# A change to a kernel

A Trainium2 kernel in raw Bass. Each change is traced through the code before it is run; then its result is given, and at the end why.

## The inputs

From the reference program:

~~~python
D_MODEL = 1024
BATCH = 1
SEQ = 256
DEPTH = 2
BLOCK = 128
EPS = 1e-6
NEG = -1e30
MLA_HEADS = 8
MLA_Q_RANK = 256
MLA_KV_RANK = 128
MLA_NOPE = 64
MLA_ROPE = 32
MLA_V = 64
MLA_WIDTH = MLA_HEADS * MLA_V
ROPE_THETA = 10000.0
SWA_HEADS = 8
SWA_KV_HEADS = 2
SWA_GROUP = SWA_HEADS // SWA_KV_HEADS
SWA_HEAD_DIM = 64
SWA_WINDOW = 128
SWA_WIDTH = SWA_HEADS * SWA_HEAD_DIM
SWA_KV_WIDTH = SWA_KV_HEADS * SWA_HEAD_DIM
DIFF_HEADS = 4
DIFF_HEAD_DIM = 64
DIFF_WIDTH = DIFF_HEADS * 2 * DIFF_HEAD_DIM
REL_BUCKETS = 32
REL_MAX_DIST = 128
REL_HEADS = SWA_HEADS + DIFF_HEADS
N_BRANCH = 3
IN_SPLITS = (MLA_Q_RANK, MLA_KV_RANK, MLA_ROPE, MLA_WIDTH,
             SWA_WIDTH, SWA_KV_WIDTH, SWA_KV_WIDTH, SWA_WIDTH,
             DIFF_WIDTH, DIFF_WIDTH, DIFF_WIDTH, DIFF_WIDTH,
             N_BRANCH * D_MODEL)
IN_COLS = sum(IN_SPLITS)
DEPTH_2 = 1
GRID_W = 64
CTX_LEN = 256
NA_HEAD_DIM = 64
N_NA_HEADS = (D_MODEL // 2) // NA_HEAD_DIM
NA_WIN_H = 8
NA_WIN_W = 16
def setup_inputs(seed=0):
    out = dict(first_inputs(seed))
    for name, value in second_inputs(seed + 1).items():
        if name != "x":
            out[name + "_2"] = value
    return out
def setup_inputs(seed=0):
    import zlib
    import numpy as np
    out = dict(_drawn_inputs(seed))
    spreads = {}
    factors = {'g_q': 2.696, 'sink': 8.0, 'g_post2_2': 4.34, 'na_rpb_2': 7.704}
    for name, (base, spread) in spreads.items():
        noise = np.random.default_rng([zlib.crc32(name.encode()), seed]).standard_normal(out[name].shape)
        drawn = base * np.exp(spread * noise) if base else spread * noise
        out[name] = jnp.asarray(drawn.astype(out[name].dtype))
    for name, factor in factors.items():
        out[name] = (out[name] * factor).astype(out[name].dtype)
    return out
~~~

## The kernel

This version passes the check below. Parts that the changes do not touch are left out, as marked.

~~~python
from contextlib import ExitStack
import math
import numpy as np
import concourse.bass as bass
from concourse import mybir
ALU = mybir.AluOpType
ACT = mybir.ActivationFunctionType
F32 = mybir.dt.float32
U32 = mybir.dt.uint32
AX_X = mybir.AxisListType.X
P = 128
D = 1024
S = 256
KT = D // P
TT = S // P
LAYERS = 2
EPS = 1e-6
# ... lines 18 to 23 left out
IN_COLS = _o
MLA_H, NOPE, ROPE, VD = 8, 64, 32, 64
# ... lines 26 to 31 stand in the diff
def layer_loads():
    loads = []
# ... lines 34 to 64 left out
    jobs = []
# ... lines 66 to 106 left out
JOB_OF = {}
# ... lines 108 to 117 left out
TURN = {}
# ... lines 119 to 133 left out
    part = (np.ceil(work / work[-1] * parts - 1e-9) - 1).astype(int)
# ... lines 135 to 146 left out
    kind, h, _ = UNITS[u]
# ... lines 148 to 168 left out
def shape_constants():
    parts, later = {}, {}
# ... lines 171 to 176 left out
    first = np.zeros((P, 1), np.float32)
# ... lines 178 to 196 left out
        later[name] = np.concatenate([head, head]).astype(np.float32)
# ... lines 198 to 200 left out
    later["high"] = (block & (i[:, None] >= i[None, :])).astype(np.float32)
    reset = np.ones((P, 512), np.float32)
    reset[:, 0] = 0.0
# ... lines 204 to 215 stand in the diff
    _o = 0
    for _k, _v in shape_constants()[_set].items():
# ... lines 218 to 246 left out
class Signal:
    def __init__(self, sem, per=0, base=0):
        self.sem, self.per, self.base, self.l, self.n = sem, per, base, 0, 0
    def enter(self, l):
        self.l, self.n = l, 0
    def at(self, l, k):
        assert not isinstance(l, int) or l * self.per + k + self.base > 0, "a wait that has nothing to wait for"
        assert isinstance(l, int) or k + self.base > 0, "a wait that may be against zero"
        return l * self.per + k + self.base
    def up(self):
        self.n += 1
        return 1
    def last(self):
        return self.at(self.l, self.n)
# ... lines 261 to 289 left out
def second_jobs():
    jobs = [("cT", i, ()) for i in range(4)]
# ... lines 292 to 302 left out
    out_load = n
# ... lines 304 to 318 left out
    for h in range(HG_H):
        jobs.append(("kvc", h, ()))
        jobs += [("kv", 2 * h + d, ()) for d in range(2)]
        if h + 1 < HG_H:
# ... lines 323 to 331 stand in the diff
LAST2 = {i: n for n, j in enumerate(JOBS2) for i in j[2]}
# ... lines 333 to 339 left out
def fill2(t):
# ... lines 341 to 347 stand in the diff
GROUP = P // CAP
MROW = FF
# ... lines 350 to 352 left out
        for kt in range(8):
# ... lines 354 to 364 left out
    for n, (_, kind, i) in enumerate(loads):
# ... lines 366 to 371 left out
def blocks_kernel(nc, A, out):
    scr_t5 = nc.dram_tensor("t5_rows", (12, 32, REL), F32, kind="Internal").ap()
    scr_na = nc.dram_tensor("na_rows", (120, 4096), F32, kind="Internal").ap()
    with ExitStack() as ctx:
        arena = ctx.enter_context(nc.sbuf_tensor("arena", [P, 53200], F32))
        psum = ctx.enter_context(nc.psum_tensor("banks", [P, 8, 512], F32))
        def sem(name):
            return ctx.enter_context(nc.semaphore(name))
        mark = [0]
        def take(n, at=None):
# ... lines 382 to 396 left out
        G1 = take(D)
# ... lines 398 to 401 left out
        b2 = mark[0]
# ... lines 403 to 412 left out
        bias = take(12 * BAND)
        e0 = mark[0]
        E = take(3 * 512)
        pT = take(2 * 512)
        th = take(2 * 512)
        cact = take(8 * 32)
        mrow = take(2 * 512)
        lv = take(NLV)
        cst2 = arena[:, 53200 - NCONST[1]:53200]
        def C(name):
            later, a, b = CONST[name]
            return (cst2 if later else cst)[:, a:b]
# ... lines 425 to 430 left out
        def view(t, a, b):
            return t.rearrange("p (a b) -> p a b", a=a, b=b)
        ident, ones = C("ident"), C("ones")
        xv, xnv = view(x, 2, D), view(xn, 2, D)
# ... lines 435 to 446 left out
        ss, ms, rs = small[:, 0:2], small[:, 2:4], small[:, 4:6]
        AB = small[:, 8:40]
# ... lines 449 to 454 left out
        s4 = small[:, 78:82]
# ... lines 456 to 462 left out
        sm2 = take(160, at=b2 + 14848 - 162)
        AB1 = [sm2[:, 64:80], sm2[:, 80:96]]
        cxv, hcTv = view(cx, 2, D), view(hcT, 8, S)
        css, cms, crs = sm2[:, 0:2], sm2[:, 2:4], sm2[:, 4:6]
        bank = [psum[:, i, :] for i in range(BANKS)]
        SB = [psum[:, 3, :], psum[:, 4, :]]
        TB, OB, MB = psum[:, 5, :], psum[:, 6, :], psum[:, 7, :]
        OBv = view(OB, 2, S)
        ring_full = [sem(f"ring_full{i}") for i in range(RING)]
        job_done = Signal(sem("product_done"), NJOB)
# ... lines 473 to 483 left out
        ysq, yms, yrs = (Signal(sem(n), k) for n, k in (("output_squares", 4), ("output_mean_square", 2), ("output_root", 2)))
        xup, xsq, xmq, xrt = (Signal(sem(n), 2) for n in ("x_updated", "x_squares", "x_mean_square", "x_root"))
        cxq, cxm, cxr, cx_ready, cx_own = (Signal(sem(n)) for n in (
            "context_squares", "context_mean_square", "context_root", "context_normalised", "context_step"))
# ... lines 488 to 524 left out
        def made(l, j):
            return (l + 1) * NJOB + j + 1
        def reader(j):
            return bank_read[j % BANKS].sem
        def free(l, j):
            return bank_read[j % BANKS].at(l, j // BANKS)
        def taken(l, j):
            return bank_read[j % BANKS].at(l, j // BANKS + 1)
# ... lines 533 to 1268 left out
        def at(a, n):
            return arena[:, a:a + n]
# ... lines 1271 to 1282 left out
        vna = take2(2048)
# ... lines 1284 to 1291 left out
        Kb2, CS2 = [vna, xn], [nab[:, 2048:4096], at(e0, 2048)]
        KD = [nab[:, 0:1024], nab[:, 1024:2048]]
# ... lines 1294 to 1300 stand in the diff
        mixv = view(mix, 8, S)
        hT3v = view(hT3, 8, S)
        vnav, Vnv, GHv = view(vna, 4, 512), view(Vn, 4, 512), view(GH, 2, 512)
# ... lines 1304 to 1309 left out
        HGv = view(HG, 2, 512)
# ... lines 1311 to 1321 stand in the diff
        sq2, ms2, rs2 = Signal(sem("squares_2")), Signal(sem("mean_square_2")), Signal(sem("inverse_root_2"))
        xn2 = Signal(sem("normalised_2"))
        cols2 = Signal(sem("modulation_columns_2"))
# ... lines 1325 to 1331 left out
        vz = Signal(sem("block_values_zeroed"))
# ... lines 1333 to 1339 stand in the diff
        @block.sync
        def _(sp):
            for i, (name, r, k, c0, w) in enumerate(LOADS2):
                if i < RING:
                    sp.wait_ge(job_done.sem, made(L2 - 1, LAST_USER[i - RING + NLOAD]))
                elif i - RING in OWN_GATE:
                    half_read = gate_read if OWN_GATE[i - RING] == 1 else gate_sum
                    sp.wait_ge(half_read.sem, half_read.at(L2, 2))
# ... lines 1348 to 1353 left out
                src = (dram(name, LAYERS, r, k, c0, w) if name == "mods_now" else
# ... lines 1355 to 1357 left out
        def _(pe):
# ... lines 1359 to 1365 left out
            def job(j, quarters=WHOLE):
# ... lines 1367 to 1380 left out
                elif kind in ("gate2", "gate3"):
                    pe.wait_ge(gate_sum.sem, gate_sum.at(L2, n + (1 if kind == "gate2" else 3)))
                    acc = mrow2 if kind == "gate2" else acc2
                    mm = pe.matmul(b, C("ones"), acc[:, 512 * n:512 * n + 512], start=True, stop=True)
                elif kind == "xT2":
                    t, hf = divmod(n, 2)
# ... lines 1387 to 1402 stand in the diff
                        for i in range(4):
                            jj = JOB2["cT" if kind == "tkc" else "xT2", i]
                            pe.wait_ge(reader(jj), taken(L2, jj))
# ... lines 1406 to 1412 left out
                elif kind in ("rq", "rk"):
                    src = qT2 if kind == "rq" else rawk
# ... lines 1415 to 1433 left out
                elif kind == "kvc":
                    for d in range(2):
                        pe.wait_ge(reader(JOB2["kkT", 2 * n + d]), taken(L2, JOB2["kkT", 2 * n + d]))
# ... lines 1437 to 1439 left out
                elif kind == "oT":
                    pe.wait_ge(hg2.sem, hg2.at(0, 2))
                    for i in range(2):
                        for t in range(2):
# ... lines 1444 to 1450 stand in the diff
                        pe.wait_ge(or2.sem, or2.at(0, 4))
                    for kt in range(8):
                        mm = pe.matmul(b, mixv[:, kt, t * P:t * P + P], slot(loads[kt // 4])[:, kt % 4, :],
# ... lines 1454 to 1531 left out
            for h in range(HG_H + 1):
# ... lines 1533 to 1546 left out
                if h < HG_H:
                    if h + 1 < HG_H:
                        for d in range(2):
# ... lines 1550 to 1557 stand in the diff
                act.wait_ge(job_done.sem, made(L2, j))
                nc.scalar.activation(outp, inp, func, **kw).then_inc(reader(j), 1)
            def modulated(kind, i, dst, ab):
                j = JOB2[kind, i]
                b = bank2(j)
                act.wait_ge(job_done.sem, made(L2, j))
                nc.scalar.activation(dst[:, 2 * i, :], b[:, 0:S], ACT.Identity, bias=ab[:, 2 * i:2 * i + 1],
                                     scale=ab[:, 8 + 2 * i:9 + 2 * i])
                nc.scalar.activation(dst[:, 2 * i + 1, :], b[:, S:2 * S], ACT.Identity, bias=ab[:, 2 * i + 1:2 * i + 2],
                                     scale=ab[:, 9 + 2 * i:10 + 2 * i]).then_inc(reader(j), 1)
# ... lines 1568 to 1570 left out
            for t in range(2):
                j = JOB2["xT2", 2 * t]
                act.wait_ge(job_done.sem, made(L2, j))
                for i in range(4):
                    ins = nc.scalar.activation(hTv[:, i, t * P:t * P + P], bank2(j)[:, i * P:i * P + P], ACT.Identity,
                                               bias=AB1[0][:, i:i + 1], scale=AB1[0][:, 8 + i:9 + i])
# ... lines 1577 to 1625 left out
            for h in range(HG_H + 1):
                if h >= 1:
# ... lines 1628 to 1631 left out
                    nc.scalar.copy(SXv[(h - 1) % 2][:, :, 0, :], view(bank2(j)[:, 0:S], 2, P)).then_inc(reader(j), 1)
                if h < HG_H:
                    for d in range(2):
                        j = JOB2["kkT", 2 * h + d]
                        act.wait_ge(job_done.sem, made(L2, j))
                        if h >= 2:
# ... lines 1638 to 1643 stand in the diff
                        if kind == "mod":
                            j = JOB2[kind, n]
                            out_job(j, mrow2[:, 512 * (n % 2):512 * (n % 2) + 512], bank2(j))
                if h == 3:
# ... lines 1648 to 1675 stand in the diff
            pool.wait_ge(cst2_in, 16)
            for t in range(2):
                for rq in range(2):
                    for h in range(NA_H):
                        src = bass.AP(tensor=scr_na.tensor, offset=(h * 15 + 7 - 2 * t - rq) * 4096,
                                      ap=[[64, 64], [4096, 4], [1, 64]])
                        pool.dma_start(nabv[64 * rq:64 * rq + 64, t, h, :].rearrange("p (a b) -> p a b", a=4), src).then_inc(nab_in, 16)
# ... lines 1683 to 1685 left out
            for n in range(4):
                pool.wait_ge(reader(JOB2["ih", n]), taken(L2, JOB2["ih", n]))
# ... lines 1688 to 1692 left out
            pool.wait_ge(ms2.sem, ms2.at(0, 1))
# ... lines 1694 to 1702 stand in the diff
            nc.vector.tensor_tensor(lb[:, 16:20], l0, l1, ALU.max).then_inc(own2.sem, own2.up())
# ... lines 1704 to 1882 left out
            dve.wait_ge(reader(JOB2["modT2", 2]), taken(L2, JOB2["modT2", 2]))
            dve.wait_ge(reader(JOB2["modT2", 3]), taken(L2, JOB2["modT2", 3]))
            nc.vector.tensor_tensor(AB2[:, 0:8], mcv[:, 0:8, 1], V("bsh2"), ALU.add)
# ... lines 1886 to 1891 stand in the diff
                dve.wait_ge(sq2.sem, sq2.at(0, 1 + t))
                nc.vector.tensor_reduce(msn[:, 4 * t:4 * t + 4], view(th[:, 512 * t:512 * t + 512], 4, P), AX_X, ALU.add).then_inc(own2.sem, own2.up())
                dve.wait_ge(own2.sem, own2.last())
                nc.vector.tensor_scalar(msn[:, 4 * t:4 * t + 4], msn[:, 4 * t:4 * t + 4], 1.0 / P, EPS, ALU.mult, ALU.add).then_inc(ms2.sem, ms2.up())
            for t in range(2):
                dve.wait_ge(rs2.sem, rs2.at(0, 1 + t))
                nc.vector.tensor_scalar(rsn[:, 4 * t:4 * t + 4], rsn[:, 4 * t:4 * t + 4], 0.5, None, ALU.mult).then_inc(own2.sem, own2.up())
                dve.wait_ge(own2.sem, own2.last())
                for h in range(4):
                    a = slice(h * P, h * P + P)
# ... lines 1902 to 1960 stand in the diff
        xs_ready, hid_ready, gt_ready, yv_ready = (Signal(sem(n)) for n in (
            "gathered_ready", "hidden_ready", "scatter_ready", "y_copied_vector"))
        tha_ready, ht_ready, ya_ready = (Signal(sem(n)) for n in ("expert_tanh", "hidden_copied", "y_copied_scalar"))
        own3 = Signal(sem("vector_step_3"))
# ... lines 1965 to 1969 left out
        def _(sp):
            for n, (e, kind, i) in enumerate(MLOADS):
                if n == 0:
                    sp.wait_ge(in2.sem, in2.at(0, 2 * HG_H))
                elif n == 6:
                    sp.wait_ge(job_done.sem, made(L2, JOB2["oT", 1]))
# ... lines 1976 to 1984 stand in the diff
                if kind == "down":
                    w_ = A["w_down_2"][0, e]
                    if i < 10:
                        hf, i2 = divmod(i, 5)
                        r0 = hf * HALF + 2 * P * i2
                        sp.dma_start(mslot[s_][:, 0:2 * D], w_[r0:r0 + 2 * P, :].rearrange("(p k) c -> p (k c)", k=2)).then_inc(moe_full[s_], 16)
# ... lines 1991 to 1994 left out
                else:
                    src = A["w_gate_2" if kind == "gate" else "w_up_2"][0, e, P * i:P * i + P, :]
                    sp.dma_start(mslot[s_], src).then_inc(moe_full[s_], 16)
            for t in range(2):
                for c in range(2):
                    a = slice(512 * c, 512 * c + 512)
                    sp.wait_ge(fin_x.sem, fin_x.at(0, 2 * t + c + 1))
                    sp.dma_start(out[0, t * P:t * P + P, a], xv[:, t, a]).then_inc(out_done, 16)
# ... lines 2003 to 2027 stand in the diff
                        pe.wait_ge(copied.sem, copied.at(0, GROUP * q))
# ... lines 2029 to 2037 stand in the diff
                return mslot[n % MRING]
            def scatter(e):
                pe.wait_ge(ya_ready.sem, ya_ready.at(0, e + 1))
                pe.wait_ge(yv_ready.sem, yv_ready.at(0, e + 1))
                pe.wait_ge(gt_ready.sem, gt_ready.at(0, e + 1))
                for t in range(2):
                    for c in range(2):
                        mm = pe.matmul(acc[2 * t + c], GT[:, e % 2, t * P:t * P + P], Y[:, 512 * c:512 * c + 512],
                                       start=e == 0, stop=e == NE - 1, skip_group_check=True)
                        if e == NE - 1:
                            mm.then_inc(tile_done.sem, tile_done.up())
                if e < NE - 1:
# ... lines 2050 to 2055 stand in the diff
                    c = slice(j // 2 * 2 * P + j % 2, j // 2 * 2 * P + j % 2 + 2 * P - 1, 2) if j < 10 else slice(LAST, HALF)
                    b = (j - 4 * pc) * P
                    mm = pe.transpose(MB[:, b:b + 64], hid[0:64, c], ident[0:64, 0:64])
                mm.then_inc(tt_done.sem, tt_done.up())
            for e in range(NE):
# ... lines 2061 to 2071 stand in the diff
                            c = (g % 2) * HALF + c0
                            w_ = min(w, FF - 64 - c)
# ... lines 2074 to 2081 left out
                            mm.then_inc(gu_done.sem, gu_done.up())
                    if kt < 7:
# ... lines 2084 to 2089 stand in the diff
                for pr in range(5):
                    tiles = []
                    for i in (2 * pr, 2 * pr + 1):
                        hf, i2 = divmod(i, 5)
# ... lines 2094 to 2109 left out
                                   start=False, stop=True)
                mm.then_inc(dn_done.sem, dn_done.up())
# ... lines 2112 to 2123 stand in the diff
                    nc.scalar.activation(hid[0:64, c0:c0 + w], bank[pc][0:64, 0:w], ACT.Tanh, scale=0.5).then_inc(tha_ready.sem, tha_ready.up())
                for pc, (c0, w) in enumerate(PIECE):
                    act.wait_ge(tt_done.sem, tt_done.at(0, 3 * e + pc + 1))
# ... lines 2127 to 2133 left out
                    ins.then_inc(ht_ready.sem, ht_ready.up())
                act.wait_ge(dn_done.sem, dn_done.at(0, e + 1))
# ... lines 2136 to 2142 stand in the diff
        @block.gpsimd
        def _(pool):
            for t in range(2):
                pool.wait_ge(fin_m.sem, fin_m.at(0, t + 1))
# ... lines 2147 to 2189 stand in the diff
                    for i in range(2):
# ... lines 2191 to 2203 stand in the diff
                    nc.vector.scalar_tensor_tensor(h_, h_, 1.0, bank[pc][0:64, 0:w], ALU.add, ALU.mult).then_inc(own3.sem, own3.up())
                    dve.wait_ge(own3.sem, own3.last())
# ... lines 2206 to 2271 left out
~~~

## The check

Each version is built for the chip and then run in the instruction-level simulator with its race detector on. The run must end, and the outputs must be finite and agree with the reference within bounds. A version can fail by a data race, a semaphore race, a deadlock, NaN or inf, wrong values, a read of memory that it has not written, or a refusal by the build. The simulator fills memory that was never written with NaN and refuses most reads of bytes that still belong to an earlier tile. The race detector takes semaphore waits and drains, with what follows from them, as order. Queue order serves between TensorE's matmuls and transposes, except in the row-tile case below; on another engine it does not order a compute instruction's write after an earlier compute instruction's read, whatever the distance. It also counts as data races, when nothing orders them, two engines on one PSUM bank and 32-partition quadrant, reads included; two matmuls from different row tiles of one tiling mode into one bank and quadrant; and two Pool instructions in which different Q7 cores both read or both write the same 16 partitions, the cores being counted from each operand's start partition. A wait on an engine's compute instruction covers its earlier compute instructions. Most reads of SBUF or PSUM bytes last written under another tensor's name are refused, padding included.

## Change 1, to the kernel above

~~~diff
--- before.py
+++ after.py
@@ -26,6 +26,7 @@
 QK = NOPE + ROPE
 BAND = 3 * P
 REL = 512
+NE, CAP, FF = 16, 32, 2752
 SLOT = 4 * 512
 RING = 6
 MRING = 13
@@ -204,12 +205,8 @@
     reset[:, S::32] = 0.0
     later["reset"] = reset
     later["turn"] = np.stack([1 - i % 2, i % 2], 1).astype(np.float32)
-    later["tok"] = np.stack([i, i + P], 1).astype(np.float32)
-    later["iota"] = np.broadcast_to(np.arange(S, dtype=np.float32), (P, S))
-    spread = np.zeros((P, 16, 32), np.float32)
-    for e in range(16):
-        spread[e, e] = 1.0
-    later["spread"] = spread.reshape(P, 512)
+    later["slot"] = (i % CAP + 1.0).astype(np.float32)[:, None]
+    later["order"] = np.broadcast_to(np.arange(1, CAP + 1, dtype=np.float32), (P, CAP))
     return parts, later
 CONST, NCONST = {}, []
 for _set in range(2):
@@ -323,9 +320,8 @@
             jobs += [("kkT", 2 * (h + 1) + d, ()) for d in range(2)]
         jobs += [(k, n, i[n] if k == "mod" else ()) for k, n in SCAN_MODS[h]]
     jobs += [("oT", n, ()) for n in range(2)]
-    for c in range(2):
-        jobs += [("wo2", 2 * c + t, (out_load + 2 * c, out_load + 2 * c + 1)) for t in range(2)]
-    jobs += [("xT3", i, ()) for i in range(4)]
+    for t in range(2):
+        jobs += [("wo2", 2 * t + c, (out_load + 2 * c, out_load + 2 * c + 1)) for c in range(2)]
     return jobs
 JOBS2 = second_jobs()
 JOB2 = {(j[0], j[1]): n for n, j in enumerate(JOBS2)}
@@ -341,7 +337,6 @@
     return finished(fill2_shares(t))
 def chunk_at(d, p):
     return p if d == 0 else (7 - p if p < 8 else 23 - p)
-NE, CAP, FF = 16, 32, 2752
 HALF = 11 * P
 LAST = 10 * P
 PIECE = [(0, 512), (512, 512), (1024, HALF - 1024)]
@@ -1294,7 +1289,7 @@
         SX = [nab[:, 2048:4096], at(e0, 2048)]
         hT3 = mix
         KTb = [vna[:, 0:1024], vna[:, 1024:2048]]
-        wr = view(vna[:, 0:8 * NE], 8, NE)
+        wr, wrs = view(mrow[:, 512:640], 8, NE), view(mrow[:, 640:768], 8, NE)
         AT = EZ[:, 0:2048]
         HG = EZ[:, 2048:3072]
         qT2v, qR2v, kr2v, kc2v = view(qT2, 4, S), view(qR2, 4, S), view(kr2, 4, S), view(kc2, 4, S)
@@ -1311,11 +1306,25 @@
         rawk = E[:, 0:1024]
         OT = [TB, OB]
         ss4 = s4
-        AB2 = sm2[:, 96:112]
+        AB2, bw = sm2[:, 96:112], sm2[:, 64:80]
         lb = sm2[:, 112:132]
         msn, rsn = sm2[:, 132:140], sm2[:, 140:148]
         nm2, dn2, rd2 = sm2[:, 148:151], sm2[:, 151:154], sm2[:, 154:157]
         dec = small[:, 8:136].rearrange("p (d h c) -> p d h c", d=2, h=4)
+        mslot = [at(12288 + MROW * i, MROW) for i in range(4)] + [at(b2 + 5120 + MROW * i, MROW) for i in range(3)]
+        mslot += [at(MROW * i, MROW) for i in range(4)] + [at(e0, MROW), at(b2 + D, MROW)]
+        assert len(mslot) == MRING
+        def part(base, *sizes):
+            out_ = []
+            for n in sizes:
+                out_.append(at(base, n))
+                base += n
+            return out_
+        OH, xsT = part(12288 + 4 * MROW, 2 * NE * CAP, 8 * P)
+        hidT, GT = part(4 * MROW, 12 * 64, 2 * S)
+        PA, mask, count, aff, vals = part(b2 + D + MROW, 2 * S, S, S, 2 * NE, CAP)
+        affT, affW = part(b2 + 5120 + 3 * MROW, S, S)
+        aff = view(aff, 2, NE)
         own2, oa2 = Signal(sem("vector_step_2")), Signal(sem("scalar_step_2"))
         nab_in = sem("window_bias_in")
         row3_in, wr_in = sem("gate_rows_3_in"), sem("router_weights_in")
@@ -1333,7 +1342,13 @@
         in2 = Signal(sem("states_used"))
         kv_done, kv_read = Signal(sem("first_tile_products")), Signal(sem("first_tile_states"))
         hg2 = Signal(sem("readout_ready"))
-        xd2 = Signal(sem("x_updated_2"))
+        wsq, wms, wrt = (Signal(sem(n)) for n in ("output_squares_2", "output_mean_square_2", "output_root_2"))
+        xd2, xq2, xm2, xr2, xs2 = (Signal(sem(n)) for n in (
+            "x_updated_2", "x_squares_2", "x_mean_square_2", "x_root_2", "x_scaled_2"))
+        xt_done, xt_scalar, xt_vector = (Signal(sem(n)) for n in ("x_transposed_2", "x_columns_scalar", "x_columns_vector"))
+        wr_ready, bw_done, bw_read = (Signal(sem(n)) for n in ("router_scaled", "router_bias_done", "router_bias_read"))
+        routed, lg_ready, ex_ready, aff_ready = (Signal(sem(n)) for n in (
+            "router_product", "router_maximum", "router_exp", "affinity_ready"))
         L2 = LAYERS
         def bank2(j):
             return bank[j % BANKS]
@@ -1387,16 +1402,12 @@
                     pe.wait_ge(xn_ready.sem, xn_ready.at(L2, t + 1))
                     for i in range(4):
                         mm = pe.transpose(b[:, i * P:i * P + P], xnv[:, t, (4 * hf + i) * P:(4 * hf + i) * P + P], ident)
-                elif kind in ("cT", "xT3"):
-                    if kind == "cT":
-                        pe.wait_ge(cx_ready.sem, cx_ready.at(0, 2))
-                    else:
-                        pe.wait_ge(xn2.sem, xn2.at(0, 1))
-                    src = cxv if kind == "cT" else xnv
+                elif kind == "cT":
+                    pe.wait_ge(cx_ready.sem, cx_ready.at(0, 2))
                     for i in range(2):
                         for t in range(2):
                             mm = pe.transpose(b[:, i * S + t * P:i * S + t * P + P],
-                                              src[:, t, (2 * n + i) * P:(2 * n + i) * P + P], ident)
+                                              cxv[:, t, (2 * n + i) * P:(2 * n + i) * P + P], ident)
                 elif kind in ("tq", "tk", "tkc", "tqh") or (kind in ("zf", "zb")):
                     ctx_ = kind == "tkc" or (kind in ("zf", "zb") and n < 2)
                     if kind in ("tkc", "tk") and n == 0:
@@ -1444,7 +1455,7 @@
                             mm = pe.transpose(b[:, i * S + t * P:i * S + t * P + P],
                                               HGv[:, t, (2 * n + i) * P:(2 * n + i) * P + P], ident)
                 elif kind == "wo2":
-                    c, t = divmod(n, 2)
+                    t, c = divmod(n, 2)
                     if n == 0:
                         pe.wait_ge(reader(JOB2["oT", 0]), taken(L2, JOB2["oT", 0]))
                         pe.wait_ge(reader(JOB2["oT", 1]), taken(L2, JOB2["oT", 1]))
@@ -1550,8 +1561,25 @@
                             job(JOB2["kkT", 2 * (h + 1) + d])
                     for kind, n in SCAN_MODS[h]:
                         job(JOB2[kind, n])
+            pe.wait_ge(wr_in, 16)
+            pe.wait_ge(cols2.sem, cols2.at(0, 1))
+            for kt in range(8):
+                mm = pe.matmul(MB[:, 2 * NE:3 * NE], AB2[:, kt:kt + 1].to_broadcast([P, P]), wr[:, kt, :], start=kt == 0, stop=kt == 7)
+            mm.then_inc(bw_done.sem, bw_done.up())
             for j in range(JOB2["oT", 0], len(JOBS2)):
                 job(j)
+            pe.wait_ge(wr_ready.sem, wr_ready.at(0, 1))
+            for t in range(2):
+                pe.wait_ge(xd2.sem, xd2.at(0, t + 1))
+                for hf in range(2):
+                    for i in range(4):
+                        mm = pe.transpose((*SB, *OT)[2 * t + hf][:, i * P:i * P + P], xv[:, t, (4 * hf + i) * P:(4 * hf + i) * P + P], ident)
+                    mm.then_inc(xt_done.sem, xt_done.up())
+                pe.wait_ge(xt_scalar.sem, xt_scalar.at(0, t + 1))
+                pe.wait_ge(xt_vector.sem, xt_vector.at(0, t + 1))
+                for kt in range(8):
+                    mm = pe.matmul((MB, SB[0])[t][:, 0:NE], hT3v[:, kt, t * P:t * P + P], wrs[:, kt, :], start=kt == 0, stop=kt == 7)
+                mm.then_inc(routed.sem, routed.up())
         @block.scalar
         def _(act):
             def out_job(j, outp, inp, func=ACT.Copy, **kw):
@@ -1638,6 +1666,7 @@
                             act.wait_ge(job_done.sem, made(L2, JOB2["kv", 2 * (h - 2) + 1]))
                         nc.scalar.copy(KTb[h % 2][:, 512 * d:512 * d + 512], bank2(j)).then_inc(reader(j), 1)
                     if h == 0:
+                        act.dma_start(wr, A["w_router_2"][0].rearrange("(k p) e -> p k e", p=P)).then_inc(wr_in, 16)
                         act.dma_start(xn[:, 0:D], A["b_mod_2"][:, 5 * D:6 * D].to_broadcast([P, D])).then_inc(row3_in, 16)
                 if h >= 1:
                     for kind, n in SCAN_MODS[h - 1]:
@@ -1648,28 +1677,41 @@
                     act.wait_ge(job_done.sem, made(L2, JOB2["modT2", 3]))
                     act.dma_start(G2, A["g_post2_2"].to_broadcast([P, D])).then_inc(row3_in, 16)
             act.wait_ge(in2.sem, in2.at(0, 8))
-            act.dma_start(wr, A["w_router_2"][0].rearrange("(k p) e -> p k e", p=P)).then_inc(wr_in, 16)
             for t in range(2):
                 nc.scalar.activation(th[:, 512 * t:512 * t + 512], OT[t], ACT.Square).then_inc(sq2.sem, sq2.up())
             for n in range(2):
                 j = JOB2["oT", n]
                 out_job(j, mix[:, 1024 + 512 * n:1024 + 512 * n + 512], bank2(j))
-            for n in range(4):
-                j = JOB2["wo2", n]
-                c, t = divmod(n, 2)
-                act.wait_ge(reader(j), taken(L2, j))
-                if n == 3:
-                    act.wait_ge(oa2.sem, oa2.last())
-                ins = nc.scalar.activation(E[:, 512 * (n % 3):512 * (n % 3) + 512], xnv[:, t, 512 * c:512 * c + 512],
-                                           ACT.Square, accum_out=s4[:, 2 * t + c:2 * t + c + 1])
-                ins.then_inc((oa2 if n < 3 else sq2).sem, (oa2 if n < 3 else sq2).up())
-            act.wait_ge(xd2.sem, xd2.at(0, 1))
-            for t in range(2):
-                ins = nc.scalar.activation(hT3[:, D * t:D * t + D], xv[:, t, :], ACT.Square, accum_out=ss4[:, t:t + 1])
-            ins.then_inc(sq2.sem, sq2.up())
-            act.wait_ge(cols2.sem, cols2.at(0, 1))
-            for i in (0, 2):
-                modulated("xT3", i, hT3v, AB2)
+            def output_squares(t):
+                for c in range(2):
+                    n = 2 * t + c
+                    j = JOB2["wo2", n]
+                    act.wait_ge(job_done.sem, made(L2, j))
+                    nc.scalar.activation(E[:, 512 * n:512 * n + 512] if n < 3 else pT[:, 0:512], bank2(j), ACT.Square,
+                                         accum_out=s4[:, n:n + 1]).then_inc(wsq.sem, wsq.up())
+            def x_squares(t):
+                act.wait_ge(xd2.sem, xd2.at(0, t + 1))
+                nc.scalar.activation(xnv[:, t, :], xv[:, t, :], ACT.Square, accum_out=ss4[:, t:t + 1]).then_inc(xq2.sem, xq2.up())
+            def x_column(t):
+                act.wait_ge(xt_done.sem, xt_done.at(0, 2 * t + 1))
+                nc.scalar.copy(hT3v[:, 0:4, t * P:t * P + P], view((*SB, *OT)[2 * t], 4, P)).then_inc(xt_scalar.sem, xt_scalar.up())
+            def x_scaled(t):
+                act.wait_ge(xr2.sem, xr2.at(0, t + 1))
+                nc.scalar.activation(xnv[:, t, :], xv[:, t, :], ACT.Copy, scale=rsn[:, 2 + t:3 + t]).then_inc(xs2.sem, xs2.up())
+            def router_exp(t):
+                act.wait_ge(lg_ready.sem, lg_ready.at(0, t + 1))
+                nc.scalar.activation(aff[:, t, :], aff[:, t, :], ACT.Exp, bias=msn[:, 4 + t:5 + t],
+                                     accum_out=msn[:, 6 + t:7 + t]).then_inc(ex_ready.sem, ex_ready.up())
+            output_squares(0)
+            x_squares(0)
+            x_scaled(0)
+            output_squares(1)
+            x_column(0)
+            x_squares(1)
+            x_column(1)
+            router_exp(0)
+            x_scaled(1)
+            router_exp(1)
         @block.gpsimd
         def _(pool):
             half = C("half")
@@ -1694,9 +1736,11 @@
             nc.gpsimd.tensor_tensor(rsn[:, 0:4], msn[:, 0:4], half[:, 0:4], ALU.pow).then_inc(rs2.sem, rs2.up())
             pool.wait_ge(ms2.sem, ms2.at(0, 2))
             nc.gpsimd.tensor_tensor(rsn[:, 4:8], msn[:, 4:8], half[:, 0:4], ALU.pow).then_inc(rs2.sem, rs2.up())
-            for k in (3, 4):
-                pool.wait_ge(ms2.sem, ms2.at(0, k))
-                nc.gpsimd.tensor_tensor(rsn[:, 0:2], msn[:, 0:2], half[:, 0:2], ALU.pow).then_inc(rs2.sem, rs2.up())
+            for t in range(2):
+                pool.wait_ge(wms.sem, wms.at(0, t + 1))
+                nc.gpsimd.tensor_tensor(rsn[:, t:t + 1], msn[:, t:t + 1], half[:, 0:1], ALU.pow).then_inc(wrt.sem, wrt.up())
+                pool.wait_ge(xm2.sem, xm2.at(0, t + 1))
+                nc.gpsimd.tensor_tensor(rsn[:, 2 + t:3 + t], msn[:, 2 + t:3 + t], half[:, 0:1], ALU.pow).then_inc(xr2.sem, xr2.up())
         @block.vector
         def _(dve):
             l0, l1 = V("lbl", 0, 4), V("lbl", 4, 4)
@@ -1886,6 +1930,9 @@
             nc.vector.tensor_tensor(AB2[:, 8:16], mcv[:, 8:16, 1], V("bsc2"), ALU.add).then_inc(own2.sem, own2.up())
             dve.wait_ge(own2.sem, own2.last())
             nc.vector.scalar_tensor_tensor(AB2[:, 8:16], AB2[:, 8:16], 1.0, V("gpre2"), ALU.add, ALU.mult).then_inc(cols2.sem, cols2.up())
+            dve.wait_ge(wr_in, 16)
+            dve.wait_ge(cols2.sem, cols2.last())
+            nc.vector.tensor_tensor(wrs, wr, AB2[:, 8:16].unsqueeze(2).to_broadcast([P, 8, NE]), ALU.mult).then_inc(wr_ready.sem, wr_ready.up())
             dve.wait_ge(row3_in, 32)
             spread_gate("gate3", G2, xn[:, 0:D], G2)
             for t in range(2):
@@ -1902,59 +1949,65 @@
                     ins = nc.vector.scalar_tensor_tensor(HGv[:, t, a], OT[t][:, a], rsn[:, 4 * t + h:4 * t + h + 1],
                                                          GHv[:, t, a], ALU.mult, ALU.mult)
                 ins.then_inc(hg2.sem, hg2.up())
-            for n in range(4):
-                j = JOB2["wo2", n]
-                c, t = divmod(n, 2)
-                dve.wait_ge(job_done.sem, made(L2, j))
-                nc.vector.tensor_copy(xnv[:, t, 512 * c:512 * c + 512], bank2(j)).then_inc(reader(j), 1)
-            dve.wait_ge(sq2.sem, sq2.at(0, 3))
-            s4v = s4.rearrange("p (t c) -> p t c", c=2)
-            nc.vector.tensor_tensor(ss, s4v[:, :, 0], s4v[:, :, 1], ALU.add).then_inc(own2.sem, own2.up())
-            dve.wait_ge(own2.sem, own2.last())
-            nc.vector.tensor_scalar(msn[:, 0:2], ss, 1.0 / D, EPS, ALU.mult, ALU.add).then_inc(ms2.sem, ms2.up())
-            dve.wait_ge(rs2.sem, rs2.at(0, 3))
-            for t in range(2):
-                nc.vector.scalar_tensor_tensor(xnv[:, t, :], xnv[:, t, :], rsn[:, t:t + 1], G1, ALU.mult, ALU.mult).then_inc(own2.sem, own2.up())
+            dve.wait_ge(bw_done.sem, bw_done.at(0, 1))
+            nc.vector.tensor_copy(bw, MB[:, 2 * NE:3 * NE]).then_inc(bw_read.sem, bw_read.up())
+            def output_mean(t):
+                dve.wait_ge(wsq.sem, wsq.at(0, 2 * t + 2))
+                nc.vector.tensor_tensor(ss[:, t:t + 1], s4[:, 2 * t:2 * t + 1], s4[:, 2 * t + 1:2 * t + 2], ALU.add).then_inc(own2.sem, own2.up())
                 dve.wait_ge(own2.sem, own2.last())
-                ins = nc.vector.tensor_tensor(xv[:, t, :], xv[:, t, :], xnv[:, t, :], ALU.add)
-            ins.then_inc(xd2.sem, xd2.up())
-            dve.wait_ge(sq2.sem, sq2.at(0, 4))
-            nc.vector.tensor_scalar(msn[:, 0:2], ss4[:, 0:2], 1.0 / D, EPS, ALU.mult, ALU.add).then_inc(ms2.sem, ms2.up())
-            dve.wait_ge(rs2.sem, rs2.at(0, 4))
-            nc.vector.tensor_scalar(xnv[:, 0, :], xv[:, 0, :], rsn[:, 0:1], None, ALU.mult)
-            nc.vector.tensor_scalar(xnv[:, 1, :], xv[:, 1, :], rsn[:, 1:2], None, ALU.mult).then_inc(xn2.sem, xn2.up())
-            for i in (1, 3):
-                j = JOB2["xT3", i]
-                b = bank2(j)
-                dve.wait_ge(job_done.sem, made(L2, j))
-                for k in range(2):
-                    kt = 2 * i + k
-                    ins = nc.vector.tensor_scalar(hT3v[:, kt, :], b[:, k * S:k * S + S], AB2[:, 8 + kt:9 + kt],
-                                                  AB2[:, kt:kt + 1], ALU.mult, ALU.add)
-                ins.then_inc(reader(j), 1)
-        mslot = [at(12288 + MROW * i, MROW) for i in range(4)] + [at(b2 + 5120 + MROW * i, MROW) for i in range(3)]
-        mslot += [at(MROW * i, MROW) for i in range(4)] + [at(e0, MROW), at(b2 + D, MROW)]
-        assert len(mslot) == MRING
-        def part(base, *sizes):
-            out_ = []
-            for n in sizes:
-                out_.append(at(base, n))
-                base += n
-            return out_
-        OH, xsT, REP = part(12288 + 4 * MROW, 2 * NE * CAP, 8 * P, 2 * P)
-        hidT, GT = part(4 * MROW, 12 * 64, 2 * S)
-        SPR, aff, own_slot, vals, idxf, idxu = part(b2 + D + MROW, 2 * NE * CAP, 2 * NE, 2 * NE, CAP, CAP, CAP)
-        affT, affW = part(b2 + 5120 + 3 * MROW, S, S)
+                nc.vector.tensor_scalar(msn[:, t:t + 1], ss[:, t:t + 1], 1.0 / D, EPS, ALU.mult, ALU.add).then_inc(wms.sem, wms.up())
+            def output_added(t):
+                dve.wait_ge(wrt.sem, wrt.at(0, t + 1))
+                js = [JOB2["wo2", 2 * t + c] for c in range(2)]
+                for c, j in enumerate(js):
+                    a = slice(512 * c, 512 * c + 512)
+                    dve.wait_ge(job_done.sem, made(L2, j))
+                    nc.vector.scalar_tensor_tensor(xnv[:, t, a], bank2(j), rsn[:, t:t + 1], G1[:, a],
+                                                   ALU.mult, ALU.mult).then_inc(reader(j), 1)
+                for j in js:
+                    dve.wait_ge(reader(j), taken(L2, j))
+                nc.vector.tensor_tensor(xv[:, t, :], xv[:, t, :], xnv[:, t, :], ALU.add).then_inc(xd2.sem, xd2.up())
+            def x_mean2(t):
+                dve.wait_ge(xq2.sem, xq2.at(0, t + 1))
+                nc.vector.tensor_scalar(msn[:, 2 + t:3 + t], ss4[:, t:t + 1], 1.0 / D, EPS, ALU.mult, ALU.add).then_inc(xm2.sem, xm2.up())
+            def x_column2(t):
+                dve.wait_ge(xt_done.sem, xt_done.at(0, 2 * t + 2))
+                nc.vector.tensor_copy(hT3v[:, 4:8, t * P:t * P + P], view((*SB, *OT)[2 * t + 1], 4, P)).then_inc(xt_vector.sem, xt_vector.up())
+            def router_maximum(t):
+                dve.wait_ge(routed.sem, routed.at(0, t + 1))
+                dve.wait_ge(xr2.sem, xr2.at(0, t + 1))
+                dve.wait_ge(bw_read.sem, bw_read.at(0, 1))
+                nc.vector.scalar_tensor_tensor(aff[:, t, :], (MB, SB[0])[t][:, 0:NE], rsn[:, 2 + t:3 + t], bw, ALU.mult, ALU.add).then_inc(own2.sem, own2.up())
+                dve.wait_ge(own2.sem, own2.last())
+                nc.vector.tensor_reduce(msn[:, 4 + t:5 + t], aff[:, t, :], AX_X, ALU.max).then_inc(own2.sem, own2.up())
+                dve.wait_ge(own2.sem, own2.last())
+                nc.vector.tensor_scalar(msn[:, 4 + t:5 + t], msn[:, 4 + t:5 + t], -1.0, None, ALU.mult).then_inc(lg_ready.sem, lg_ready.up())
+            def router_share(t):
+                dve.wait_ge(ex_ready.sem, ex_ready.at(0, t + 1))
+                nc.vector.reciprocal(rsn[:, 4 + t:5 + t], msn[:, 6 + t:7 + t]).then_inc(own2.sem, own2.up())
+                dve.wait_ge(own2.sem, own2.last())
+                nc.vector.tensor_scalar(aff[:, t, :], aff[:, t, :], rsn[:, 4 + t:5 + t], None, ALU.mult).then_inc(aff_ready.sem, aff_ready.up())
+            output_mean(0)
+            output_added(0)
+            x_mean2(0)
+            output_mean(1)
+            x_column2(0)
+            output_added(1)
+            router_maximum(0)
+            x_column2(1)
+            x_mean2(1)
+            router_share(0)
+            router_maximum(1)
+            router_share(1)
         hid = at(e0 + MROW, HALF)
         Y = G1
-        OH, SPR = view(OH, 2, NE * CAP), view(SPR, 2, NE * CAP)
-        aff, own_slot, REP = view(aff, 2, NE), view(own_slot, 2, NE), view(REP, 2, P)
-        idxu = idxu.bitcast(U32)
+        OH = view(OH, 2, NE * CAP)
         xsT, GT, hTv3 = view(xsT, 8, P), view(GT, 2, S), view(hidT, 12, 64)
         acc = [SB[0], SB[1], TB, OB]
         moe_full = [sem(f"expert_slot_full{i}") for i in range(MRING)]
-        routed = Signal(sem("router_product"))
-        rv, ra = Signal(sem("router_step")), Signal(sem("router_exp"))
+        rows_ready, ranked, oh_ready, aff_copied = (Signal(sem(n)) for n in (
+            "affinity_rows", "ranks_ready", "one_hot_ready", "affinity_rows_copied"))
+        gt_rows = Signal(sem("expert_ranks_spread"))
         gx_done, gu_done, tt_done, dn_done, sc_done = (Signal(sem(n)) for n in (
             "tokens_gathered", "gate_up_done", "hidden_transposed", "down_done", "scattered"))
         rows_used = Signal(sem("weight_rows_used"))
@@ -1976,9 +2029,9 @@
                 elif n == 7:
                     sp.wait_ge(job_done.sem, made(L2, JOB2["wo2", 3]))
                 elif n == 11:
-                    sp.wait_ge(sq2.sem, sq2.at(0, 3))
+                    sp.wait_ge(wsq.sem, wsq.at(0, 4))
                 elif n == 12:
-                    sp.wait_ge(routed.sem, routed.at(0, 1))
+                    sp.wait_ge(routed.sem, routed.at(0, 2))
                 elif n >= MRING:
                     sp.wait_ge(rows_used.sem, USED[n - MRING])
                 s_ = n % MRING
@@ -2003,25 +2056,18 @@
             sp.wait_ge(out_done, 64)
         @block.tensor
         def _(pe):
-            pe.wait_ge(wr_in, 16)
-            for i in range(4):
-                pe.wait_ge(reader(JOB2["xT3", i]), taken(L2, JOB2["xT3", i]))
             for t in range(2):
-                for kt in range(8):
-                    mm = pe.matmul(MB[:, t * NE:t * NE + NE], hT3v[:, kt, t * P:t * P + P], wr[:, kt, :], start=kt == 0, stop=kt == 7)
+                pe.wait_ge(aff_ready.sem, aff_ready.at(0, t + 1))
+                pe.transpose((SB[1], TB)[t][0:NE, 0:P], aff[:, t, :], ident).then_inc(rows_ready.sem, rows_ready.up())
+            pe.wait_ge(ranked.sem, ranked.at(0, 1))
+            for t in range(2):
+                mm = pe.transpose(MB[:, t * NE:t * NE + NE], PA[0:NE, t * P:t * P + P], ident[0:NE, 0:NE])
             mm.then_inc(routed.sem, routed.up())
-            pe.wait_ge(rv.sem, rv.at(0, 3))
-            for t in range(2):
-                mm = pe.transpose(MB[0:NE, t * P:t * P + P], aff[:, t, :], ident)
-            mm.then_inc(routed.sem, routed.up())
-            pe.wait_ge(rv.sem, rv.at(0, 5))
-            pe.matmul(MB, ones[0:NE, :], SPR[0:NE, 0, :], start=True, stop=True).then_inc(routed.sem, routed.up())
-            pe.wait_ge(rv.sem, rv.at(0, 6))
-            for k in range(2):
-                mm = pe.matmul(MB[:, NE * k:NE * k + NE], REP[0:NE, k, :], ident[0:NE, 0:NE], start=True, stop=True)
-            mm.then_inc(routed.sem, routed.up())
-            pe.wait_ge(rv.sem, rv.at(0, 7))
             def gather(q):
+                to = acc if q == 0 else bank
+                pe.wait_ge(oh_ready.sem, oh_ready.at(0, 1 if q == 0 else 2))
+                if q == 0:
+                    pe.wait_ge(xs2.sem, xs2.at(0, 2))
                 for i in range(2):
                     if q > 0:
                         copied = ya_ready if i == 0 else yv_ready
@@ -2029,9 +2075,15 @@
                     for k in range(4):
                         for t in range(2):
                             kt = 4 * i + k
-                            mm = pe.matmul(bank[i][:, k * P:k * P + P], xnv[:, t, kt * P:kt * P + P],
+                            mm = pe.matmul(to[i][:, k * P:k * P + P], xnv[:, t, kt * P:kt * P + P],
                                            OH[:, t, q * P:q * P + P], start=t == 0, stop=t == 1)
                     mm.then_inc(gx_done.sem, gx_done.up())
+            def spread_ranks(e):
+                if e == 0:
+                    pe.wait_ge(aff_copied.sem, aff_copied.at(0, 2))
+                else:
+                    pe.wait_ge(ht_ready.sem, ht_ready.at(0, 3 * e))
+                pe.matmul(MB, ident[0:NE, e:e + 1].to_broadcast([NE, P]), PA[0:NE, :], start=True, stop=True).then_inc(gt_rows.sem, gt_rows.up())
             def arrived(e, kind, i):
                 n = MLOAD_OF[e, kind, i]
                 pe.wait_ge(moe_full[n % MRING], FULL[n])
@@ -2050,6 +2102,8 @@
                     mm.then_inc(sc_done.sem, sc_done.up())
             def turn(e, pc):
                 pe.wait_ge(hid_ready.sem, hid_ready.at(0, 3 * e + pc + 1))
+                if pc == 0:
+                    pe.wait_ge(gt_ready.sem, gt_ready.at(0, e + 1))
                 if e > 0 or pc > 0:
                     pe.wait_ge(ht_ready.sem, ht_ready.at(0, 3 * e + pc))
                 for j in range(4 * pc, min(4 * pc + 4, 11)):
@@ -2061,11 +2115,13 @@
                 q, e4 = divmod(e, GROUP)
                 if e4 == 0:
                     gather(q)
-                    pe.wait_ge(xs_ready.sem, xs_ready.at(0, 2 * q + 2))
+                    pe.wait_ge(xs_ready.sem, xs_ready.at(0, 2 * q + (1 if q == 0 else 2)))
                 else:
                     pe.wait_ge(ya_ready.sem, ya_ready.at(0, e))
                     pe.wait_ge(yv_ready.sem, yv_ready.at(0, e))
                 for kt in range(8):
+                    if e == 0 and kt == 4:
+                        pe.wait_ge(xs_ready.sem, xs_ready.at(0, 2))
                     wg, wu = arrived(e, "gate", kt), arrived(e, "up", kt)
                     for pc, (c0, w) in enumerate(PIECE):
                         for g in range(4):
@@ -2084,6 +2140,8 @@
                         mm.then_inc(rows_used.sem, rows_used.up())
                     if kt == 0 and e > 0:
                         scatter(e - 1)
+                    if kt == 1:
+                        spread_ranks(e)
                 for pc in range(3):
                     turn(e, pc)
                 started, n, total = set(), 0, 22
@@ -2112,12 +2170,6 @@
             scatter(NE - 1)
         @block.scalar
         def _(act):
-            act.wait_ge(rv.sem, rv.at(0, 1))
-            for t in range(2):
-                ins = nc.scalar.activation(aff[:, t, :], MB[:, NE * t:NE * t + NE], ACT.Exp, bias=rsn[:, t:t + 1],
-                                           accum_out=rsn[:, 2 + t:3 + t])
-            ins.then_inc(ra.sem, ra.up())
-            act.wait_ge(sq2.sem, sq2.at(0, 4))
             for e in range(NE):
                 for pc, (c0, w) in enumerate(PIECE):
                     act.wait_ge(gu_done.sem, gu_done.at(0, 3 * e + pc + 1))
@@ -2136,7 +2188,7 @@
                 if e > 0:
                     act.wait_ge(sc_done.sem, sc_done.at(0, e))
                 nc.scalar.copy(Y[:, 0:512], bank[0]).then_inc(ya_ready.sem, ya_ready.up())
-            scratch = (OH[:, 0, :], OH[:, 1, :], SPR[:, 0, :], SPR[:, 1, :])
+            scratch = (OH[:, 0, :], OH[:, 1, :], xsT[:, 0:4, :].rearrange("p a b -> p (a b)"), xsT[:, 4:8, :].rearrange("p a b -> p (a b)"))
             for n in range(4):
                 act.wait_ge(tile_done.sem, tile_done.at(0, n + 1))
                 nc.scalar.activation(scratch[n], acc[n], ACT.Square, accum_out=s4[:, n:n + 1]).then_inc(fin_a.sem, fin_a.up())
@@ -2147,43 +2199,32 @@
                 nc.gpsimd.tensor_tensor(rsn[:, t:t + 1], msn[:, t:t + 1], C("half")[:, 0:1], ALU.pow).then_inc(fin_p.sem, fin_p.up())
         @block.vector
         def _(dve):
-            dve.wait_ge(routed.sem, routed.at(0, 1))
-            nc.vector.tensor_reduce(rsn[:, 0:2], view(MB[:, 0:2 * NE], 2, NE), AX_X, ALU.max).then_inc(own2.sem, own2.up())
-            dve.wait_ge(own2.sem, own2.last())
-            nc.vector.tensor_scalar(rsn[:, 0:2], rsn[:, 0:2], -1.0, None, ALU.mult).then_inc(rv.sem, rv.up())
-            dve.wait_ge(ra.sem, ra.at(0, 1))
-            nc.vector.reciprocal(rsn[:, 4:6], rsn[:, 2:4]).then_inc(own2.sem, own2.up())
-            dve.wait_ge(own2.sem, own2.last())
+            cur, nxt, other = PA[0:NE, S:2 * S], affT[0:NE, :], affW[0:NE, :]
             for t in range(2):
-                nc.vector.tensor_scalar(aff[:, t, :], aff[:, t, :], rsn[:, 4 + t:5 + t], None, ALU.mult).then_inc(rv.sem, rv.up())
-            dve.wait_ge(routed.sem, routed.at(0, 2))
-            cur, nxt = affT[0:NE, :], affW[0:NE, :]
-            nc.vector.tensor_copy(cur, MB[0:NE, 0:S]).then_inc(own2.sem, own2.up())
-            dve.wait_ge(own2.sem, own2.last())
+                dve.wait_ge(rows_ready.sem, rows_ready.at(0, t + 1))
+                nc.vector.tensor_copy(cur[:, t * P:t * P + P], (SB[1], TB)[t][0:NE, 0:P]).then_inc(aff_copied.sem, aff_copied.up())
+            dve.wait_ge(aff_copied.sem, aff_copied.last())
             for r in range(CAP // 8):
                 a = slice(8 * r, 8 * r + 8)
                 nc.vector.max(vals[0:NE, a], cur).then_inc(own2.sem, own2.up())
                 dve.wait_ge(own2.sem, own2.last())
-                nc.vector.max_index(idxu[0:NE, a], vals[0:NE, a], cur).then_inc(own2.sem, own2.up())
+                nc.vector.match_replace(nxt, vals[0:NE, a], cur, -1.0).then_inc(own2.sem, own2.up())
                 dve.wait_ge(own2.sem, own2.last())
-                if r < CAP // 8 - 1:
-                    nc.vector.match_replace(nxt, vals[0:NE, a], cur, -1.0).then_inc(own2.sem, own2.up())
-                    dve.wait_ge(own2.sem, own2.last())
-                    cur, nxt = nxt, cur
-            nc.vector.tensor_copy(idxf[0:NE, :], idxu[0:NE, :]).then_inc(own2.sem, own2.up())
+                cur, nxt, other = nxt, other, nxt
+            nc.vector.tensor_scalar(mask[0:NE, :], cur, 0.0, None, ALU.is_lt).then_inc(own2.sem, own2.up())
             dve.wait_ge(own2.sem, own2.last())
-            sp_ = view(C("spread")[0:NE, :], NE, CAP)
-            for k, src in enumerate((idxf, vals)):
-                nc.vector.tensor_copy(view(REP[0:NE, k, :], 4, CAP), src[0:NE, :].unsqueeze(1).to_broadcast([NE, 4, CAP]))
-                nc.vector.tensor_tensor(view(SPR[0:NE, k, :], NE, CAP), sp_,
-                                        src[0:NE, :].unsqueeze(1).to_broadcast([NE, NE, CAP]), ALU.mult).then_inc(rv.sem, rv.up())
+            nc.vector.tensor_tensor_scan(count[0:NE, :], ones[0:NE, 0:1].to_broadcast([NE, S]), mask[0:NE, :], 0.0,
+                                         ALU.mult, ALU.add).then_inc(own2.sem, own2.up())
+            dve.wait_ge(own2.sem, own2.last())
+            nc.vector.tensor_tensor(PA[0:NE, 0:S], mask[0:NE, :], count[0:NE, :], ALU.mult).then_inc(ranked.sem, ranked.up())
             dve.wait_ge(routed.sem, routed.at(0, 3))
-            for t in range(2):
-                ins = nc.vector.tensor_scalar(OH[:, t, :], MB, C("tok")[:, t:t + 1], None, ALU.is_equal)
-            ins.then_inc(rv.sem, rv.up())
-            dve.wait_ge(routed.sem, routed.at(0, 4))
-            nc.vector.tensor_copy(own_slot, view(MB[:, 0:2 * NE], 2, NE)).then_inc(rv.sem, rv.up())
-            dve.wait_ge(rv.sem, rv.last())
+            for first, last in ((0, GROUP), (GROUP, NE)):
+                n = last - first
+                for t in range(2):
+                    ins = nc.vector.tensor_tensor(view(OH[:, t, CAP * first:CAP * last], n, CAP),
+                                                  C("order").unsqueeze(1).to_broadcast([P, n, CAP]),
+                                                  MB[:, t * NE + first:t * NE + last].unsqueeze(2).to_broadcast([P, n, CAP]), ALU.is_equal)
+                ins.then_inc(oh_ready.sem, oh_ready.up())
             for e in range(NE):
                 q, e4 = divmod(e, GROUP)
                 if e4 == 0:
@@ -2191,13 +2232,15 @@
                         dve.wait_ge(gx_done.sem, gx_done.at(0, 2 * q + i + 1))
                         for k in range(4):
                             kt = 4 * i + k
-                            ins = nc.vector.tensor_scalar(xsT[:, kt, :], bank[i][:, k * P:k * P + P], AB2[:, 8 + kt:9 + kt],
+                            ins = nc.vector.tensor_scalar(xsT[:, kt, :], (acc if q == 0 else bank)[i][:, k * P:k * P + P], AB2[:, 8 + kt:9 + kt],
                                                           AB2[:, kt:kt + 1], ALU.mult, ALU.add)
                         ins.then_inc(xs_ready.sem, xs_ready.up())
                 if e >= 2:
                     dve.wait_ge(sc_done.sem, sc_done.at(0, e - 1))
-                nc.vector.tensor_scalar(GT[:, e % 2, :], C("iota"), own_slot[:, 0, e:e + 1],
-                                        own_slot[:, 1, e:e + 1], ALU.is_equal, ALU.mult).then_inc(gt_ready.sem, gt_ready.up())
+                dve.wait_ge(gt_rows.sem, gt_rows.at(0, e + 1))
+                nc.vector.tensor_copy(affW, MB[:, S:2 * S]).then_inc(own3.sem, own3.up())
+                dve.wait_ge(own3.sem, own3.last())
+                nc.vector.scalar_tensor_tensor(GT[:, e % 2, :], MB[:, 0:S], C("slot"), affW, ALU.is_equal, ALU.mult).then_inc(gt_ready.sem, gt_ready.up())
                 for pc, (c0, w) in enumerate(PIECE):
                     dve.wait_ge(tha_ready.sem, tha_ready.at(0, 3 * e + pc + 1))
                     h_ = hid[0:64, c0:c0 + w]
~~~

### Trace

1. Hunks in order.
   - Constants: `NE, CAP, FF` move up. `tok`, `iota` and `spread` (770 columns) give way to `slot` and `order` (33).
   - Jobs: `wo2` becomes t-major, and the four `xT3` jobs go.
   - Views: `wr`/`wrs` sit in `mrow[:, 512:768]` and `bw` in `sm2[:, 64:80]`. The expert buffers are named earlier, with `PA, mask, count` replacing `SPR`.
   - New signals appear.
   - PE gains the `bw` product in MB columns 32:48, x transposes into SB/TB/OB, and router products into MB and SB[0].
   - ACT, Pool and DVE get a per-t chain.
   - Expert block: selection by mask and scan, ranks transposed into MB, `spread_ranks` per expert, and first gather into `acc`.

2. Constants. `cst2` starts at `53200 - NCONST[1]`, so it shrinks by 737 columns and nothing new lies under it. `slot` is `i % 32 + 1`, shape [128,1]; `order` is [128,32] holding 1..32. No printed line still uses `tok`, `iota` or `spread`.

3. Jobs. n = 0..3 maps to (t,c) = (0,0),(0,1),(1,0),(1,1), and the consumer's `t, c = divmod(n, 2)` agrees. Loads follow c. `wo2` 3 is still the last job, so MLOADS 7 waiting for it still protects the ring.

4. Does ACT's square of a `wo2` bank collide with DVE's read or PE's refill? ACT does not raise `reader(j)`. DVE's `scalar_tensor_tensor` on that bank waits `wrt` t+1; Pool raises that after `wms`, which waits `wsq.at(0, 2t+2)`, hence after both squares. DVE then raises the reader. ACT, DVE and PE are in sequence on each bank.

5. `wr` in `mrow`. The DMA at ACT's h == 0 targets mrow columns 512:640, and `wrs` takes 640:768. From e0, `mrow` begins at 1536+1024+1024+256 = 3840, so `wr` begins at 4352. Slot 11 ends at 2752 and `hid` at 2752+1408 = 4160: clear. `mod` jobs at later h write `mrow2`, whose definition is left out; whether it aliases `mrow` cannot be settled here.

6. `bw` product. PE waits `wr_in` 16 and `cols2` 1. DVE raises `cols2` once, after `own2`, which covers both halves of AB2. Could PE wait here for something behind it? DVE reaches `cols2` after the modT2 readers, and modT2 precedes oT in the job list, as ACT's h == 3 wait requires; `gate3` and `hg2` come later on DVE. No cycle shows. DVE copies MB 32:48 into `bw` after `bw_done`. PE's next MB write, router t=0, waits `xt_vector` 1, a later DVE instruction. The second `start` clears bits, not data, as the Trainium skill's PSUM page says, and `bw` is out by then. bytes alias AB1[0], which ACT read far earlier; DVE has since waited `sq2` from ACT. Who used MB inside the scan is partly left out; the DVE uses precede `cols2`.

7. Walk the queues for deadlock.
   - ACT: squares(0) [`wsq` 1,2], x_squares(0) needs `xd2` 1, x_scaled(0) needs `xr2` 1, squares(1) [`wsq` 3,4].
   - DVE: mean(0), added(0) gives `xd2` 1, x_mean2(0) needs `xq2` 1, mean(1) needs `wsq` 4, x_column2(0) needs `xt_done` 2.
   - PE: `wo2` 3 needs an earlier bank freed by added(0); then `xt_done` 1,2, `xt_scalar` 1, `xt_vector` 1, `routed` 1.
   - Pool: `wms` 1, `xm2` 1, `wms` 2, `xm2` 2, in the order DVE supplies them.
   - Second t: added(1) gives `xd2` 2, PE `xt_done` 3,4; ACT x_column(0), x_squares(1), x_column(1) give `xt_scalar` 2; DVE maximum(0) then x_column2(1) give `xt_vector` 2, so `routed` 2. ACT exp(0) needs maximum(0), already passed; x_scaled(1) needs x_mean2(1), which precedes share(0). The chain ends.

8. Aliases in that chain. `hT3 = mix`: does x_column(0) overwrite what `wo2` t=1 reads? It waits `xt_done`, issued after every `wo2` job on PE. `ss4 = s4`: x_squares(0) writes column 0 after `xd2` 1, later than mean(0)'s read; x_squares(1) writes column 1, also read by then. `xnv[:, t]`: DVE product, ACT scratch, ACT scaled value, ordered by `xd2` and by `xq2`→`xm2`→`xr2`. `E` takes n = 0,1,2 and `pT` n = 3; MLOADS 11 waits `wsq` 4.

9. PSUM of the router. t=0 transposes go to SB[0] (ACT reads) and SB[1] (DVE); t=1 to TB and OB. Router t=1 reuses SB[0] after `xt_scalar` 1. Affinity rows go to SB[1] and TB, whose reads `xt_vector` 1 and `xt_scalar` 2 closed. MLOADS 12 waits `routed` 2, when both reads of hT3 are over. Algebra: logits = (x·wrs)·rs + bw, the folded norm and bias.

10. Space from b2: PA 3776–4288, mask to 4544, count to 4800, aff to 4832, vals to 4864, below 5120. `aff` is now first written after `routed` 1, when PE has ended all `wo2`. The other tenants of those bytes are left out.

11. Selection. `cur, nxt, other` = PA half, affT, affW. Round 0 reads PA and writes affT; round 1 affT→affW; round 2 affW→affT; round 3 affT→affW. PA survives; `cur` ends as affW with 32 entries at −1. Each step waits `own2`. The scan does 1·state + mask, and mask·count gives ranks 1..32, 0 elsewhere. `ones` and mask both start in quadrant 0.

12. OH compares `order` with MB ranks [128, t·16+e], one PSUM input, after `routed` 3. Does `spread_ranks(0)` overwrite MB while the second OH group reads it? At kt == 1 PE has passed `xs_ready` 1, raised by DVE after both groups. PA's rank half is ordered by PE's earlier `ranked` wait, its affinity half by `aff_copied` 2.

13. GT. `spread_ranks(e)` gives out[p,:] = PA[e,:]. DVE copies columns 256:512 to affW, waits `own3`, then multiplies the slot match by it: one PSUM input again. At the next expert, is the affW rewrite ordered after the previous read on DVE's own queue? `gt_rows` e+2 follows `turn(e,0)`, which waited `gt_ready` e+1, so yes. MB for `turn` pc 0 waits that too, and `spread_ranks(e)` waits `ht_ready` 3e. At e = 15 the counts are `gt_rows` 16, `gt_ready` 16 and `ht_ready` 45. Neither queue waits on a later self: DVE needs only kt == 1 of the same expert, and scatter(e−1) needs `gt_ready` e.

14. First gather into SB[0], SB[1]: DVE read both before `oh_ready`. Gate/up for e = 0 writes `bank`, so `xs_ready` 1 suffices until kt 4, where 2 is waited. scatter(0) starts in `acc` after `gt_ready` 1, later than both xsT reads. The final scratch in xsT is 4·128 = 512 columns, written after `tile_done`, when PE has no more reads of it.

15. Legality. Zero-step stationary operands (`to_broadcast` on AB2 and `ident`) have one partition step and a free step of 0; the Trainium skill does not forbid that form. ACT Copy with a [128,1] scale is the pointer scale of its ScalarE page. Pool touches SBUF only.

16. No fault is established. Residual doubts are `mrow2` against `mrow`, and hidden tenants of b2+3776. The riskiest new access is the affW/MB reuse per expert, closed by `pe.wait_ge(gt_ready.sem, gt_ready.at(0, e + 1))` in `turn`. The forecast is a pass.

Verdict before the run: it passes the check (chance of passing: 76 in 100).

### Result

The version passed the check. It also gave the right result on a Trainium2 chip.

## Why change 1 passed

A near version failed with a data race:

~~~text
PsumBankConflict: PSUM bank conflict (core 0): DVE READ(banks) and the earlier PE WRITE(banks) both use PSUM bank 7, partitions 0-31, and nothing orders them: the earlier instruction is PE instruction #2652 and engine DVE is only synchronized with PE instructions through #2651.
Prior Instruction I-7558 :  PE Matmult wait:S[affinity_ready]>=1 out=[dt.float32@banks_set+3840:[[4096, 16], [1, 128]]] in=[dt.float32@arena_set+30720:[[53200, 128], [1, 128]], dt.float32@arena_set+36831:[[53200, 128], [1, 16]]] start_tensor_calc=True stop_tensor_calc=True is_transpose=True tile_size=(128, 32) tile_position=(0, 0)  update:S[affinity_rows]++1
[cut]
~~~

From that version to this one (the hunks that bear on the fault; 2 others are left out):

~~~diff
--- before.py
+++ after.py
@@ -1579,5 +1579,5 @@
                 pe.wait_ge(xt_vector.sem, xt_vector.at(0, t + 1))
                 for kt in range(8):
-                    mm = pe.matmul(MB[:, t * NE:t * NE + NE], hT3v[:, kt, t * P:t * P + P], wrs[:, kt, :], start=kt == 0, stop=kt == 7)
+                    mm = pe.matmul((MB, SB[0])[t][:, 0:NE], hT3v[:, kt, t * P:t * P + P], wrs[:, kt, :], start=kt == 0, stop=kt == 7)
                 mm.then_inc(routed.sem, routed.up())
         @block.scalar
@@ -1978,5 +1978,5 @@
                 dve.wait_ge(xr2.sem, xr2.at(0, t + 1))
                 dve.wait_ge(bw_read.sem, bw_read.at(0, 1))
-                nc.vector.scalar_tensor_tensor(aff[:, t, :], MB[:, t * NE:t * NE + NE], rsn[:, 2 + t:3 + t], bw, ALU.mult, ALU.add).then_inc(own2.sem, own2.up())
+                nc.vector.scalar_tensor_tensor(aff[:, t, :], (MB, SB[0])[t][:, 0:NE], rsn[:, 2 + t:3 + t], bw, ALU.mult, ALU.add).then_inc(own2.sem, own2.up())
                 dve.wait_ge(own2.sem, own2.last())
                 nc.vector.tensor_reduce(msn[:, 4 + t:5 + t], aff[:, t, :], AX_X, ALU.max).then_inc(own2.sem, own2.up())
@@ -2059,5 +2059,5 @@
             for t in range(2):
                 pe.wait_ge(aff_ready.sem, aff_ready.at(0, t + 1))
-                pe.transpose(MB[0:NE, S + t * P:S + t * P + P], aff[:, t, :], ident).then_inc(rows_ready.sem, rows_ready.up())
+                pe.transpose((SB[1], TB)[t][0:NE, 0:P], aff[:, t, :], ident).then_inc(rows_ready.sem, rows_ready.up())
             pe.wait_ge(ranked.sem, ranked.at(0, 1))
             for t in range(2):
@@ -2203,9 +2200,9 @@
         @block.vector
         def _(dve):
-            cur, nxt = affT[0:NE, :], affW[0:NE, :]
+            cur, nxt, other = PA[0:NE, S:2 * S], affT[0:NE, :], affW[0:NE, :]
             for t in range(2):
                 dve.wait_ge(rows_ready.sem, rows_ready.at(0, t + 1))
-                nc.vector.tensor_copy(cur[:, t * P:t * P + P], MB[0:NE, S + t * P:S + t * P + P]).then_inc(own2.sem, own2.up())
-            dve.wait_ge(own2.sem, own2.last())
+                nc.vector.tensor_copy(cur[:, t * P:t * P + P], (SB[1], TB)[t][0:NE, 0:P]).then_inc(aff_copied.sem, aff_copied.up())
+            dve.wait_ge(aff_copied.sem, aff_copied.last())
             for r in range(CAP // 8):
                 a = slice(8 * r, 8 * r + 8)
~~~

The tight place is the overlap of two token tiles. On DVE `router_share(0)` raises `aff_ready` 1 before `router_maximum(1)` runs. On PE the tile-0 transpose follows the tile-1 router product, waits only for `aff_ready` 1, and so may write while DVE still reads that product.

In the near version both used `MB`: the read was `MB[:, t * NE:t * NE + NE]`, the write `MB[0:NE, S + t * P:S + t * P + P]`. The message's output offset 3840 is 7·512 + 256: bank 7, column 256, t = 0. The DVE read is likely `router_maximum(1)`, ordered only through #2651, likely the last tile-1 router matmul; the transpose is #2652. Disjoint columns do not help. The rule, from the message and the PSUM page, is one engine per bank and quadrant unless ordered.

Here `(MB, SB[0])[t][:, 0:NE]` puts the tile-1 product in bank 3, and `(SB[1], TB)[t][0:NE, 0:P]` puts the rows in banks 4 and 5. Their old readers are done: `xt_scalar` 1 covers `SB[0]`, `xt_vector` 1 covers `SB[1]`, `xt_scalar` 2 covers `TB`. The next write to `MB` waits for `ranked`, and the next to `SB[0]` for `oh_ready`, both raised by DVE after its reads.

The trace in hindsight. The forecast was right. Step 9 decided it: it put the tile-1 product in SB[0] and the rows in SB[1] and TB, and closed those banks' old readers. It did not ask whether the tile-0 transpose, released by `aff_ready` 1, overlaps `router_maximum(1)`; only the bank split it recorded answers that, and step 16 named the affW/MB reuse as riskiest instead. No step that bears on the result is false. One word in step 3 is wrong: `wo2` 3 is not "still" the last job, since before the change the four `xT3` jobs came after it; it is the last job only in the new list. Step 15 rested a legality check on the absence of a rule; the build and the chip run settle it. Steps 5, 6 and 10 left doubts on left-out lines (`mrow2`, earlier users of MB, tenants of those bytes); the pass reports no fault there.

To carry over. When a change overlaps two tiles' chains, check for each PE write into a PSUM bank whether its wait covers every other engine's last read of that bank and quadrant, the other tile's reads in different columns included; a wait for the first tile's result does not cover a read of the second tile that the engine issues after raising that result.
